# A change to a kernel

A Trainium2 kernel in Tile for eight cores. Each change is traced through the code before it is run; then its result is given, and at the end why.

## The inputs

From the reference program:

~~~python
D_MODEL = 1024
BATCH = 1
SEQ = 1024
DEPTH = 1
DEC_BATCH = 1
DEC_SEQ = 2048
PAST_LEN = 128
FOURIER_GROUPS = 4
FOURIER_GROUP_DIM = 128
FOURIER_WIDTH = FOURIER_GROUPS * FOURIER_GROUP_DIM
N_HEADS = 8
N_KV_HEADS = 2
HEAD_DIM = 64
ATTN_WIDTH = N_HEADS * HEAD_DIM
KV_WIDTH = N_KV_HEADS * HEAD_DIM
WINDOW = 128
BLOCK = 128
N_BUCKETS = 32
MAX_DISTANCE = 128
MIX_WIDTH = FOURIER_WIDTH + ATTN_WIDTH
IN_WIDTH = FOURIER_WIDTH + ATTN_WIDTH + 2 * KV_WIDTH
N_EXPERTS = 16
CAPACITY_FACTOR = 2
D_EXPERT = 1024
EPS = 1e-6
kernel_name = "hybrid_fnet_swa_ec_encoder"
_drawn_inputs = setup_float32
def setup_float32(seed: int = 0) -> dict:
    key = jax.random.key(0)
    ks = jax.random.split(key, 16)
    f32 = jnp.float32
    nrm = lambda k, shape, scale: jax.random.normal(k, shape, f32) * scale
    return {
        "x_prompt": nrm(ks[0], (BATCH, SEQ, D_MODEL), 1.0),
        "x_sample": nrm(ks[1], (DEC_BATCH, DEC_SEQ, D_MODEL), 1.0),
        "w_in": nrm(ks[2], (DEPTH, D_MODEL, IN_WIDTH), D_MODEL ** -0.5),
        "w_fourier": nrm(ks[3], (DEPTH, FOURIER_GROUPS, FOURIER_GROUP_DIM, FOURIER_GROUP_DIM), FOURIER_GROUP_DIM ** -0.5),
        "attn_sink": nrm(ks[4], (DEPTH, N_HEADS), 0.5),
        "rel_bias": nrm(ks[5], (N_BUCKETS, N_HEADS), 0.1),
        "w_out": nrm(ks[6], (DEPTH, MIX_WIDTH, D_MODEL), MIX_WIDTH ** -0.5),
        "norm_mix": 1.0 + nrm(ks[7], (DEPTH, D_MODEL), 0.02),
        "norm_ffn": 1.0 + nrm(ks[8], (DEPTH, D_MODEL), 0.02),
        "w_router": nrm(ks[9], (DEPTH, D_MODEL, N_EXPERTS), D_MODEL ** -0.5),
        "w_gate": nrm(ks[10], (DEPTH, N_EXPERTS, D_MODEL, D_EXPERT), D_MODEL ** -0.5),
        "w_up": nrm(ks[11], (DEPTH, N_EXPERTS, D_MODEL, D_EXPERT), D_MODEL ** -0.5),
        "w_down": nrm(ks[12], (DEPTH, N_EXPERTS, D_EXPERT, D_MODEL), D_EXPERT ** -0.5),
        "norm_final": 1.0 + nrm(ks[13], (D_MODEL,), 0.02),
    }
def setup_float32(seed=0):
    import zlib
    import numpy as np
    out = dict(_drawn_inputs(seed))
    spreads = {}
    factors = {'attn_sink': 8.0,
     'rel_bias': 5.646,
     'norm_mix': 4.055,
     'norm_ffn': 3.86,
     'norm_final': 2.745}
    for name, (base, spread) in spreads.items():
        noise = np.random.default_rng([zlib.crc32(name.encode()), seed]).standard_normal(out[name].shape)
        drawn = base * np.exp(spread * noise) if base else spread * noise
        out[name] = __import__('jax').numpy.asarray(drawn.astype(out[name].dtype))
    for name, factor in factors.items():
        out[name] = (out[name] * factor).astype(out[name].dtype)
    return out
def setup_inputs():
    return {k: jnp.asarray(v).astype(jnp.bfloat16) for k, v in setup_float32(0).items()}
~~~

## The kernel

This version passes the check below. Parts that the changes do not touch are left out, as marked.

~~~python
import ml_dtypes
import numpy as np
import concourse.bass as bass
import concourse.libnrt as libnrt
from concourse import mybir
from concourse.libnrt import PhysicalAddress
from concourse.kernels.custom_comms.operand import get_peer_info
BF = mybir.dt.bfloat16
F16 = mybir.dt.float16
F32 = mybir.dt.float32
U32 = mybir.dt.uint32
AF = mybir.ActivationFunctionType
ALU = mybir.AluOpType
AX = mybir.AxisListType
EPS = 1e-6
NEG = -1e30
GROUPS = [list(range(8))]
KM = 15
NIT = 6
SLO = -127.0
SHI = 1.0
def input_shard_spec():
    e = (None, ("core_a", "core_b", "hbm"), None, None)
    return {"w_gate": e, "w_up": e, "w_down": e}
def t5_bucket(rel):
    ret = np.where(rel > 0, 16, 0)
    n = np.abs(rel)
    large = 8 + (np.log(np.maximum(n, 1).astype(np.float32) / np.float32(8)) / np.float32(np.log(16.0)) * np.float32(8)).astype(np.int32)
    large = np.minimum(large, 15)
    return ret + np.where(n < 8, n, large)
def make_consts():
# ... lines 32 to 38 left out
    for core in range(8):
        for t in range(3):
            S, n1 = (1024, core) if t == 0 else (2048, 2 * core + t - 1)
            a = ang + 2 * np.pi * n1 * p[None, :] / S
            tw[core, :, t, 0] = np.cos(a)
            tw[core, :, t, 1] = np.sin(a)
# ... lines 45 to 48 left out
    a = 2 * np.pi * np.outer(R, R) / 8
    same = (q[:, None] == q[None, :]) / np.sqrt(8)
    d2[:, 0, 0] = np.cos(a) * same
    d2[:, 0, 1] = -np.sin(a) * same
    i2, R2, q8 = p // 64, (p // 8) % 8, p % 8
    n1 = 2 * R2 + i2
    a = 2 * np.pi * np.outer(n1, n1) / 16
    same = (q8[:, None] == q8[None, :]) / 4.0
    d2[:, 1, 0] = np.cos(a) * same
    d2[:, 1, 1] = -np.sin(a) * same
# ... lines 59 to 64 left out
    c["oneh"] = oh.astype(np.float16)
    L1 = (p[:, None] // 16 < p[None, :] // 16)
    Hs = (p[:, None] // 16 == p[None, :] // 16)
    Lq = Hs & (p[:, None] % 16 < p[None, :] % 16)
    c["pfx"] = np.concatenate([L1, Hs, Lq, np.ones((128, 128))], 1).astype(np.float16)
    c["iota"] = np.tile(np.arange(256), (128, 1)).astype(np.float16)
    vp = np.zeros((128, 2, 8, 4))
    vp[..., 0] = np.arange(8)[None, None, :]
    vp[..., 1] = p[:, None, None]
    vs = np.zeros((128, 2, 2, 8, 4))
    vs[..., 0] = 2 * np.arange(8)[None, None, None, :] + np.arange(2)[None, None, :, None]
    vs[..., 1] = p[:, None, None, None]
    c["val"] = np.concatenate([vp.reshape(128, -1), vs.reshape(128, -1)], 1).astype(np.float16)
    ed = np.zeros((8, 128, 4, 128), np.float32)
# ... lines 79 to 93 left out
def kernel(tc, ins, outs):
    nc = tc.nc
    C = make_consts()
    K = {n: nc.inline_tensor(a, name="cst_" + n) for n, a in C.items()}
    pid = nc.partition_id()
    xp, xs = ins["x_prompt"][0], ins["x_sample"][0]
    Hd = [nc.dram_tensor("h_p", [1024, 1024], F16), nc.dram_tensor("h_s", [2048, 1024], F16)]
    Pd = [[nc.dram_tensor("p_p", [1024, 1024], BF)],
          [nc.dram_tensor("p_s0", [2048, 512], BF), nc.dram_tensor("p_s1", [2048, 512], BF)]]
    bd = nc.dram_tensor("bias_d", [8, 512], BF)
    from contextlib import ExitStack
    ctx = ExitStack()
    ctx.enter_context(nc.allow_non_contiguous_dma(reason="small strided loads"))
    cp = ctx.enter_context(tc.sbuf_pool(name="cst", bufs=1))
    pb = ctx.enter_context(tc.sbuf_pool(name="mid", bufs=1))
    wg0 = ctx.enter_context(tc.sbuf_pool(name="wg0", bufs=1))
    psp = ctx.enter_context(tc.psum_pool(name="ps", bufs=8))
    def ps(shape, dt=F32):
        return psp.tile(shape, dt, tag="bank", name="bank")
    alt = [0]
    def evac(out, in_, eng=None):
        alt[0] += 1
        e = eng or ("v" if alt[0] % 2 else "s")
        if e == "v":
            return nc.vector.tensor_copy(out, in_)
        return nc.scalar.copy(out, in_)
    pacm = tc.sbuf_pool(name="ph1", bufs=1)
    pa = pacm.__enter__()
    def cload(pool, name, shape, dt, src=None, eng=None):
        t = pool.tile(shape, dt, name="c_" + name)
        (eng or nc.sync).dma_start(out=t[:], in_=K[name][:, :] if src is None else src)
        return t
    XS = [pa.tile([128, 8, 128], BF, name="XSp"), pa.tile([128, 8, 256], BF, name="XSs")]
    XC = [pa.tile([128, 8, 384], BF, name="XCp"), pa.tile([128, 8, 512], BF, name="XCs")]
    WI = pa.tile([128, 8, 1280], BF, name="WI")
    WG = WI[:].bitcast(F16)
    wi = ins["w_in"][0].rearrange("(k p) n -> p k n", p=128)
    def tload(dst, src):
        nc.sync.dma_start_transpose(out=dst, in_=src)
# ... lines 133 to 136 left out
    RB = pa.tile([33, 8], BF, name="RB")
# ... lines 138 to 140 left out
    gm = pa.tile([128, 8], BF, name="gm")
# ... lines 142 to 146 left out
    WF = pa.tile([128, 4, 128], BF, name="WF")
    nc.scalar.dma_start(out=WF[:], in_=ins["w_fourier"][0].rearrange("g c d -> c g d"))
    TW = pa.tile([128, 3, 3, 128], F16, name="TW")
# ... lines 150 to 152 left out
    sink = cp.tile([128, 8], BF, name="sink")
# ... lines 154 to 159 left out
    WO = pb.tile([128, 8, 1024], BF, name="WO", tag="big")
    nc.sync.dma_start(out=WO[:], in_=ins["w_out"][0].rearrange("(k p) n -> p k n", p=128))
    XR = cp.tile([128, 3, 1024], BF, name="XR")
# ... lines 163 to 165 left out
    GF = cp.tile([128, 1024], BF, name="GF")
    nc.sync.dma_start(out=GF[:], in_=ins["norm_ffn"][:, :].to_broadcast([128, 1024]))
    WR = cp.tile([128, 8, 16], BF, name="WR")
# ... lines 169 to 174 left out
    GL = cp.tile([128, 1024], BF, name="GL")
    nc.sync.dma_start(out=GL[:], in_=ins["norm_final"][:].unsqueeze(0).to_broadcast([128, 1024]))
    W = {}
    chain = []
    def bulk(out, in_):
        i = nc.sync.dma_start(out=out, in_=in_)
        if len(chain) >= 2:
            tc.add_manual_dep(i.ins, chain[-2].ins.name, mybir.DependencyInfo(mybir.DependencyClass.Sync, mybir.DependencyReason.DATA), reason="bulk loads in pairs")
        chain.append(i)
    def wload(pool, n, e):
        t = pool.tile([128, 8, 1024], BF, name=f"{n}{e}")
        src = ins["w_" + n][0, e].rearrange("(k p) n -> p k n", p=128)
        for c in range(0, 8, 2):
            bulk(t[:, c:c + 2, :], src[:, c:c + 2, :])
        W[n, e] = t
    wload(wg0, "gate", 0)
    Z = pa.tile([128, 512], BF, name="Z")
    nc.gpsimd.memset(Z[:], 0.0)
    for D, n in ((Pd[0][0], 16), (Pd[1][0], 16), (Pd[1][1], 16)):
        for c in range(0, 128, 32):
            bulk(D[:, :].flatten().rearrange("(p j f) -> p j f", p=128, j=n)[c:c + 32], Z[c:c + 32].unsqueeze(1).to_broadcast([32, n, 512]))
    epst = cp.tile([128, 1], F32, name="epst")
    nc.vector.memset(epst[:], EPS)
    mhalf = cp.tile([128, 1], F32, name="mhalf")
    nc.vector.memset(mhalf[:], -0.5)
    onesb = pa.tile([128, 128], BF, name="onesb")
    nc.vector.memset(onesb[:], 1.0 / 1024)
    gmf = pa.tile([128, 8], F32, name="gmf")
    nc.vector.tensor_copy(gmf[:], gm[:])
    sinkf = cp.tile([128, 8], F32, name="sinkf")
    nc.vector.tensor_scalar(sinkf[:], sink[:], -1.0, None, ALU.mult)
    pt = ps([8, 512])
    nc.tensor.matmul(pt[:], lhsT=RB[:, :], rhs=oneh[:, :], start=True, stop=True)
    bsb = pa.tile([8, 512], BF, name="bsb")
    nc.vector.tensor_copy(bsb[:], pt[:])
    nc.gpsimd.dma_start(out=bd[:, :], in_=bsb[:])
    B1 = pb.tile([128, 8, 384], BF, name="B1", tag="g6", bufs=2)
    src = bd[:, :]
    BQ = pa.tile([128, 8, 384], BF, name="BQ", tag="SQ", bufs=2)
    nc.gpsimd.dma_start(out=BQ[:], in_=bass.AP(tensor=src.tensor, offset=src.offset, ap=[[1, 128], [512, 8], [1, 384]]))
    CW = pa.tile([128, 4, 256], F16, name="CW")
    RBC = {}
    RTC = {}
    def stats(nm, X, n, tok):
        pt = ps([128, n])
        nt = n // 128
        if tok:
            pt2 = ps([128, 2 * nt])
        for kh in range(2):
            SQ = pa.tile([128, 4, n], BF, name="SQ" + nm, tag="SQ", bufs=2)
            nc.vector.tensor_tensor(SQ[:, 0:2], X[:, 4 * kh:4 * kh + 2], X[:, 4 * kh:4 * kh + 2], ALU.mult)
            nc.scalar.activation(SQ[:, 2:4], X[:, 4 * kh + 2:4 * kh + 4], AF.Square)
            for k in range(4):
                nc.tensor.matmul(pt[:], lhsT=onesb[:], rhs=SQ[:, k, :], start=kh == 0 and k == 0, stop=kh == 1 and k == 3)
            if tok:
                for t in range(nt):
                    for k in range(4):
                        nc.tensor.matmul(pt2[:, kh * nt + t:kh * nt + t + 1], lhsT=SQ[:, k, t * 128:(t + 1) * 128], rhs=onesb[:, 0:1], start=k == 0, stop=k == 3)
        r = pa.tile([128, n], F32, name="rb" + nm)
        nc.scalar.activation(r[:], pt[:], AF.Ln, bias=epst[:])
        nc.scalar.activation(r[:], r[:], AF.Exp, scale=-0.5)
        RBC[nm] = r
        if tok:
            r = pa.tile([128, nt], F32, name="rt" + nm)
            nc.vector.tensor_copy(r[:], pt2[:, 0:nt])
            nc.vector.tensor_tensor(r[:], r[:], pt2[:, nt:2 * nt], ALU.add)
            nc.scalar.activation(r[:], r[:], AF.Ln, bias=epst[:])
            nc.scalar.activation(r[:], r[:], AF.Exp, scale=-0.5)
            RTC[nm] = r
    stats("s0", XS[0], 128, False)
    stats("c0", XC[0], 384, True)
    for k in range(8):
        if k % 4 == 3:
            nc.gpsimd.tensor_scalar(WG[:, k, :], WI[:, k, :], gmf[:, k:k + 1], 1.0, ALU.mult, ALU.mult)
        else:
            nc.vector.tensor_scalar(WG[:, k, :], WI[:, k, :], gmf[:, k:k + 1], None, ALU.mult)
    for s in range(2):
        pt = ps([128, 512])
        nc.tensor.matmul(pt[:], lhsT=dft[:, s * 128:(s + 1) * 128], rhs=WF[:].rearrange("p g d -> p (g d)"), start=True, stop=True)
        evac(CW[:, :, s * 128:(s + 1) * 128], pt[:].rearrange("p (g d) -> p g d", g=4))
    for h in range(8):
        pt = ps([128, 384])
        nc.tensor.matmul(pt[:], lhsT=flip[:], rhs=BQ[:, h, :], start=True, stop=True)
        evac(B1[:, h, :], pt[:])
    Y = pb.tile([128, 3, 2, 512], F16, name="Y", tag="g6", bufs=2)
    def fourier(seq):
        n = 128 * (1 + seq)
        zfT = pa.tile([128, 4, n], F16, name=f"zfT{seq}")
        for m in range(4):
            pt = ps([128, n])
            for k in range(8):
                nc.tensor.matmul(pt[:], lhsT=WG[:, k, m * 128:(m + 1) * 128], rhs=XS[seq][:, k, :], start=k == 0, stop=k == 7)
            nc.vector.tensor_tensor(zfT[:, m, :], pt[:], RBC[f"s{seq}"][:], ALU.mult)
        for t in range(seq, 1 + 2 * seq):
            l = t - seq
            UV = pa.tile([128, 2, 4, 128], F16, name="UV", tag="UV", bufs=2)
            for gh in range(2):
                pt = ps([128, 2, 2, 128])
                for g2 in range(2):
                    g = gh * 2 + g2
                    nc.tensor.matmul(pt[:, g2].rearrange("p a b -> p (a b)"), lhsT=zfT[:, g, l * 128:(l + 1) * 128], rhs=CW[:, g, :], start=True, stop=True)
                evac(UV[:, :, gh * 2:gh * 2 + 2, :], pt[:].rearrange("p g v d -> p v g d"))
            u = UV[:, 0].rearrange("p g d -> p (g d)")
            v = UV[:, 1].rearrange("p g d -> p (g d)")
            pr = ps([128, 512])
            nc.tensor.matmul(pr[:], lhsT=TW[:, t, 0], rhs=u, start=True, stop=False)
            nc.tensor.matmul(pr[:], lhsT=TW[:, t, 2], rhs=v, start=False, stop=True)
            pi = ps([128, 512])
            nc.tensor.matmul(pi[:], lhsT=TW[:, t, 0], rhs=v, start=True, stop=False)
            nc.tensor.matmul(pi[:], lhsT=TW[:, t, 1], rhs=u, start=False, stop=True)
            evac(Y[:, t, 0, :], pr[:])
            evac(Y[:, t, 1, :], pi[:])
    qT, kT, V = {}, {}, {}
    def qkv(seq):
        nq, nk = (128, 384) if seq == 0 else (256, 512)
        X, rb, rt = XC[seq], RBC[f"c{seq}"], RTC[f"c{seq}"]
        qT[seq] = pb.tile([128, 4, nq], F16, name=f"qT{seq}", tag="g4", bufs=4)
        KV = pb.tile([128, 3, nk], F16, name=f"KV{seq}", tag="g4", bufs=4)
        kT[seq] = (KV[:, 0, :], KV[:, 2, :])
        V[seq] = KV[:, 1, :].rearrange("p (t d) -> p t d", d=128)
        pt = ps([128, nk])
        for k in range(8):
            nc.tensor.matmul(pt[:], lhsT=WG[:, k, 1024:1152], rhs=X[:, k, :], start=k == 0, stop=k == 7)
        nc.vector.tensor_tensor(kT[seq][0], pt[:], rb[:], ALU.mult)
        nc.scalar.copy(KV[0:64, 2, :], KV[64:128, 0, :])
        nc.scalar.copy(KV[64:128, 2, :], KV[0:64, 0, :])
        for m in range(4):
            pt = ps([128, nq])
            for k in range(8):
                nc.tensor.matmul(pt[:], lhsT=WG[:, k, 512 + m * 128:640 + m * 128], rhs=X[:, k, 128:128 + nq], start=k == 0, stop=k == 7)
            nc.vector.scalar_tensor_tensor(qT[seq][:, m, :], pt[:], 0.125, rb[:, 128:128 + nq], ALU.mult, ALU.mult)
        for t in range(nk // 128):
            pt = ps([128, 128])
            for k in range(8):
                nc.tensor.matmul(pt[:], lhsT=X[:, k, t * 128:(t + 1) * 128], rhs=WG[:, k, 1152:1280], start=k == 0, stop=k == 7)
            nc.scalar.activation(V[seq][:, t, :], pt[:], AF.Copy, scale=rt[:, t:t + 1])
    A = [pb.tile([128, 1, 8, 64], F16, name="Ap"), pb.tile([128, 2, 8, 64], F16, name="As")]
    def attend(seq):
        heads = [(b, h) for b in range(1 + seq) for h in range(8)]
        st = {}
        blk = {}
        def score(i):
            b, h = heads[i]
            if h == 0:
                nm = cp.tile([128, 8], F32, name="nm", tag="nm", bufs=2)
                den = cp.tile([128, 8], F32, name="den", tag="den", bufs=2)
                blk[b] = (nm, den)
            nm, den = blk[b]
            m, par, s = h // 2, h % 2, h // 4
            rows = slice(64 * par, 64 * par + 64)
            ed = {(0, 0): [(0, 0), (1, 256)], (1, 0): [(2, 0)], (1, 1): [(3, 256)]}[seq, b]
            sp = ps([128, 384])
            nc.tensor.matmul(sp[:], lhsT=qT[seq][rows, m, b * 128:(b + 1) * 128], rhs=kT[seq][s ^ par][rows, b * 128:b * 128 + 384], start=True, stop=False)
            for j, (v, c) in enumerate(ed):
                nc.tensor.matmul(sp[:, c:c + 128], lhsT=ident[:], rhs=edge[:, v, :], start=False, stop=j == len(ed) - 1)
            tt = pb.tile([128, 384], F32, name="tt", tag="tt", bufs=3)
            nc.vector.tensor_tensor_reduce(tt[:], sp[:], B1[:, h, :], -1.0, sinkf[:, h:h + 1], ALU.add, ALU.min, accum_out=nm[:, h:h + 1])
            P = pb.tile([128, 384], F16, name="P", tag="P", bufs=4)
            nc.scalar.activation(P[:], tt[:], AF.Exp, bias=nm[:, h:h + 1], scale=-1.0, accum_out=den[:, h:h + 1])
            st[i] = P
        def trans(i):
            P = st.pop(i)
            tp = ps([128, 3, 128], F16)
            for j in range(3):
                nc.tensor.transpose(tp[:, j, :], P[:, j * 128:(j + 1) * 128], ident[:])
            PT = pb.tile([128, 3, 128], F16, name="PT", tag="PT", bufs=3)
            evac(PT[:], tp[:], "s" if i % 8 in (1, 4, 6) else "v")
            st[i, "t"] = PT
        def apply(i):
            b, h = heads[i]
            s = h // 4
            PT = st.pop((i, "t"))
            if h == 0:
                blk[b, "o"] = ps([128, 8, 64])
            op = blk[b, "o"]
            for j in range(3):
                nc.tensor.matmul(op[:, h, :], lhsT=PT[:, j, :], rhs=V[seq][:, b + j, s * 64:s * 64 + 64], start=j == 0, stop=j == 2)
            if h == 7:
                nm, den = blk[b]
                ex = cp.tile([128, 8], F32, name="ex", tag="ex", bufs=2)
                nc.vector.tensor_tensor(ex[:], nm[:], sinkf[:], ALU.subtract)
                nc.scalar.activation(ex[:], ex[:], AF.Exp)
                nc.vector.tensor_tensor(den[:], den[:], ex[:], ALU.add)
                nc.vector.reciprocal(den[:], den[:])
                nc.vector.tensor_tensor(A[seq][:, b], op[:], den[:].unsqueeze(2).to_broadcast([128, 8, 64]), ALU.mult)
        for i in range(len(heads) + 4):
            if i < len(heads):
                score(i)
            if 2 <= i < len(heads) + 2:
                trans(i - 2)
            if i >= 4:
                apply(i - 4)
            yield
    YR = {}
    AR = {}
    def send_y(cc, sem, seq):
        if seq == 0:
            return cc.remote_dma_broadcast_einops(YR[0][:], Y[:, 0].rearrange("p r f -> p (r f)"), remote_sem=sem, rearrange="R (S q) f -> S (R q) f")
        n = 0
        for i in range(2):
            n += cc.remote_dma_broadcast_einops(YR[1][64 * i:64 * i + 64], Y[:, 1 + i].rearrange("p r f -> p (r f)"), remote_sem=sem, rearrange="R (S G q) f -> S (R q) G f", sizes={"G": 2})
        return n
    def send_a(cc, sem, seq):
        return cc.remote_dma_broadcast_einops(AR[seq][:], A[seq][:].rearrange("p t h d -> p (t h d)"), remote_sem=sem, rearrange="R (S q) f -> S (R q) f")
    def send(seq):
        YR[0] = pb.tile([128, 1024], F16, name="YRp")
        AR[0] = pb.tile([128, 512], F16, name="ARp")
        with tc.collective(replica_groups=GROUPS, shared_outs=[YR[seq][:], AR[seq][:]], sems=2, stream=f"s{seq}") as cc:
            s0, s1 = cc.sems
            i0 = send_y(cc, s0, seq)
            i1 = send_a(cc, s1, seq)
            cc.wait_inc(s0, i0, acquire=[YR[seq][:]])
            cc.wait_inc(s1, i1, acquire=[AR[seq][:]])
    X1 = cp.tile([128, 3, 1024], F32, name="X1")
    SL = cp.tile([128, 3, 2, 16], F32, name="SL")
    ssx = cp.tile([128, 3, 2], F32, name="ssx")
    RS = [cp.tile([128, 8, 2, 2], F32, name="RSp"), cp.tile([128, 8, 4, 2], F32, name="RSs")]
    H2 = {}
    def rstd_of(ss, out):
        nc.gpsimd.tensor_scalar(out, ss, 1.0 / 1024, EPS, ALU.mult, ALU.add)
        nc.gpsimd.tensor_tensor(out, out, mhalf[:], ALU.pow)
    MTs, PJ = {}, {}
    def warm(n):
        pt = ps([128, 512])
        for _ in range(n):
            nc.tensor.matmul(pt[:], lhsT=ident[:], rhs=WO[:, 0, 0:512], start=True, stop=True)
    def mid_y(seq):
        nt = 1 + seq
        N = 128 * nt
        MT = pb.tile([128, 8, N], F16, name="MT", tag="MT")
        MTs[seq] = MT
        for m in range(4):
            pt = ps([128, N])
            for G in range(nt):
                if seq == 0:
                    o = pt[:]
                    ys = [YR[0][:, r * 512 + m * 128:r * 512 + m * 128 + 128] for r in range(2)]
                    ds = [d2[:, r * 128:(r + 1) * 128] for r in range(2)]
                else:
                    o = pt[:].rearrange("p (x q) -> p x q", q=16)[:, :, 8 * G:8 * G + 8]
                    ys = [YR[1][:, G, r * 512 + m * 128:r * 512 + m * 128 + 128] for r in range(2)]
                    ds = [d2[:, 256 + r * 128:256 + (r + 1) * 128].rearrange("p (x q) -> p x q", q=8) for r in range(2)]
                for r in range(2):
                    nc.tensor.matmul(o, lhsT=ys[r], rhs=ds[r], start=r == 0, stop=r == 1)
            evac(MT[:, m, :], pt[:])
            if m % 2:
                yield
        for i in range(nt):
            for n in range(2):
                pt = ps([128, 512])
                for k in range(4):
                    nc.tensor.matmul(pt[:], lhsT=MT[:, k, i * 128:(i + 1) * 128], rhs=WO[:, k, n * 512:(n + 1) * 512], start=k == 0, stop=False)
                nc.tensor.matmul(pt[:], lhsT=ident[:], rhs=XR[:, seq + i, n * 512:(n + 1) * 512], start=False, stop=False)
                PJ[seq, i, n] = pt
                yield
    def mid_a(seq):
        nt = 1 + seq
        MT = MTs[seq]
        for i in range(nt):
            pt = ps([128, 4, 128], F16)
            for k in range(4):
                nc.tensor.transpose(pt[:, k, :], AR[seq][:, i * 512 + k * 128:i * 512 + (k + 1) * 128], ident[:])
            nc.scalar.copy(MT[:, 4:6, i * 128:(i + 1) * 128], pt[:, 0:2])
            nc.vector.tensor_copy(MT[:, 6:8, i * 128:(i + 1) * 128], pt[:, 2:4])
        yield
        for i in range(nt):
            t = seq + i
            for n in range(2):
                pt = PJ[seq, i, n]
                c = slice(n * 512, (n + 1) * 512)
                for k in range(4, 8):
                    nc.tensor.matmul(pt[:], lhsT=MT[:, k, i * 128:(i + 1) * 128], rhs=WO[:, k, c], start=False, stop=k == 7)
                junk = pb.tile([128, 512], BF, name="junk_s", tag="junk")
                nc.scalar.activation(junk[:], pt[:], AF.Square, accum_out=ssx[:, t, n:n + 1])
                yield
            rs = cp.tile([128, 1], F32, name="rsx", tag="rsx", bufs=2)
            nc.vector.tensor_tensor(rs[:], ssx[:, t, 0:1], ssx[:, t, 1:2], ALU.add)
            nc.scalar.activation(rs[:], rs[:], AF.Ln, bias=epst[:], scale=1.0 / 1024)
            nc.scalar.activation(rs[:], rs[:], AF.Exp, scale=-0.5)
            H2[t] = cp.tile([128, 1024], F16, name="H2", tag="H2", bufs=2)
            for n in range(2):
                c = slice(n * 512, (n + 1) * 512)
                nc.vector.scalar_tensor_tensor(H2[t][:, c], PJ[seq, i, n][:], rs[:], GF[:, c], ALU.mult, ALU.mult)
            yield
        hTs = []
        for i in range(nt):
            t = seq + i
            pt = ps([128, 8, 128], F16)
            for k in range(8):
                nc.tensor.transpose(pt[:, k, :], H2[t][:, k * 128:(k + 1) * 128], ident[:])
            hT = pb.tile([128, 8, 128], F16, name="h2T", tag="h2T", bufs=2)
            evac(hT[:, 0:4], pt[:, 0:4], "s")
            evac(hT[:, 4:8], pt[:, 4:8], "v")
            hTs.append(hT)
            yield
        shs = []
        for i in range(nt):
# ... lines 472 to 475 left out
            mx = cp.tile([128, 1], F32, name="lmx", tag="lmx", bufs=2)
            nc.vector.reduce_max(mx[:], lg[:], axis=AX.X)
            sh = cp.tile([128, 16], F32, name="lsh", tag="lsh", bufs=2)
            nc.vector.tensor_scalar(sh[:], lg[:], mx[:], None, ALU.subtract)
            e = cp.tile([128, 16], F32, name="lex", tag="lex", bufs=2)
            sm = cp.tile([128, 1], F32, name="lsm", tag="lsm", bufs=2)
            nc.scalar.activation(e[:], sh[:], AF.Exp, accum_out=sm[:])
            ls = cp.tile([128, 1], F32, name="lls", tag="lls", bufs=2)
            nc.scalar.activation(ls[:], sm[:], AF.Ln)
            shs.append((sh, e, sm, ls))
            yield
        for i in range(nt):
            for n in range(2):
                nc.scalar.copy(X1[:, seq + i, n * 512:(n + 1) * 512], PJ[seq, i, n][:])
        for i in range(nt):
            t = seq + i
            sh, e, sm, ls = shs[i]
            nc.vector.reciprocal(sm[:], sm[:])
            nc.vector.tensor_scalar(SL[:, t, 1, :], e[:], sm[:], None, ALU.mult)
            nc.vector.tensor_scalar(SL[:, t, 0, :], sh[:], ls[:], -100.0, ALU.subtract, ALU.max)
        yield
    def send_rs(cc, sem, seq):
        nt = 1 + seq
        return cc.remote_dma_broadcast_einops(RS[seq][:], SL[:, seq:seq + nt].rearrange("p t v (S e) -> p (t v) S e", S=8), remote_sem=sem, rearrange="R p t S e -> S p R t e")
    def send_h(cc, sem, seq):
        nt = 1 + seq
        n = 0
        for i in range(nt):
            o = Hd[seq][:, :].rearrange("(r t p) f -> t r p f", r=8, t=nt)[i]
            n += cc.remote_dma_broadcast_einops(o, H2[seq + i][:], remote_sem=sem, repeat="R p f -> S R p f")
        return n
    GT, IX = {}, {}
    p3 = cp
    def topk(seq):
# ... lines 510 to 513 left out
        s = p3.tile([128, 2, ncol], F32, name="s" + n)
        nc.vector.tensor_copy(s[:].rearrange("p e (t r) -> p e t r", t=nt), RS[seq][:].rearrange("p r (t v) e -> p e t r v", v=2)[:, :, :, :, 0])
        lo = p3.tile([128, 2], F32, name="lo" + n)
        nc.vector.memset(lo[:], SLO)
        hi = p3.tile([128, 2], F32, name="hi" + n)
        T = [p3.tile([128, KM], F32, name=f"T{e}", tag=f"T{e}") for e in range(2)]
        base = p3.tile([128, 2, KM], F32, name="base", tag="base")
        M = [p3.tile([128, KM, ncol], F16, name=f"M{e}", tag=f"M{e}") for e in range(2)]
        cnt = [p3.tile([128, KM], F32, name=f"cnt{e}", tag=f"cnt{e}") for e in range(2)]
        mst = p3.tile([128, 2], F32, name="mst", tag="mst")
        def stp(it):
            return steps[:, it * 2 * KM:(it + 1) * 2 * KM].rearrange("p (e m) -> p e m", e=2)
        for e in range(2):
            nc.vector.tensor_scalar(T[e][:], stp(0)[:, e], SLO, None, ALU.add)
        for it in range(NIT):
            step = float(np.float32((SHI - SLO) / (KM + 1) ** (it + 1)))
            for e in range(2):
                nc.vector.tensor_tensor(M[e][:], s[:, e].unsqueeze(1).to_broadcast([128, KM, ncol]), T[e][:].unsqueeze(2).to_broadcast([128, KM, ncol]), ALU.is_ge)
            if it < NIT - 1:
                nc.vector.tensor_tensor(base[:], stp(it + 1), lo[:].unsqueeze(2).to_broadcast([128, 2, KM]), ALU.add)
            yield
            pts = [ps([128, KM, ncol]) for e in range(2)]
            for e in range(2):
# ... lines 537 to 544 left out
            nc.vector.scalar_tensor_tensor(lo[:], mst[:], step, lo[:], ALU.mult, ALU.add)
        nc.vector.tensor_scalar(hi[:], lo[:], step, None, ALU.add)
        sel = p3.tile([128, 2, 2, ncol], F16, name="sel" + n)
        inc = p3.tile([128, 2, 2, ncol], F32, name="inc" + n)
        ge = p3.tile([128, 2, ncol], F32, name="ge" + n)
# ... lines 550 to 554 left out
        exc = p3.tile([128, 2, 2, ncol], F16, name="exc" + n)
        nc.vector.tensor_tensor(exc[:], inc[:], sel[:], ALU.subtract)
        tot = p3.tile([128, 4], F16, name="tot" + n)
        nc.vector.tensor_copy(tot[:], inc[:].rearrange("p a e c -> p (a e) c")[:, :, ncol - 1])
        yield
        pt = ps([128, 4 * ncol + 4])
        nc.tensor.matmul(pt[:, 4 * ncol:4 * ncol + 4], lhsT=pfx[:, 384:512], rhs=tot[:], start=True, stop=True)
# ... lines 562 to 565 left out
        pos = p3.tile([128, 4 * ncol + 4], F32, name="pos" + n)
# ... lines 567 to 578 left out
        gx = p3.tile([128, 2, ncol], F32, name="gx" + n)
        nc.vector.tensor_copy(gx[:].rearrange("p e (t r) -> p e t r", t=nt), RS[seq][:].rearrange("p r (t v) e -> p e t r v", v=2)[:, :, :, :, 1])
        nc.vector.tensor_copy(vt[:, :, :, 2], gx[:])
        nc.vector.tensor_tensor(vt[:, :, :, 3], gx[:], vt[:, :, :, 2], ALU.subtract)
        yield
        npool = 2 * seq
        ohp = {}
        for e in range(2):
            for c in range(ncol - npool, ncol):
                oh = pb.tile([128, cap], F16, name="ohp", tag="P", bufs=4)
                nc.gpsimd.tensor_scalar(oh[:], iota[:, 0:cap], pe[:, e, c:c + 1], 0.0, ALU.is_equal, ALU.add)
                ohp[e, c] = oh
        for e in range(2):
            pts = [ps([128, 4]) for _ in range(nt)]
            for c in range(ncol):
                if (e, c) in ohp:
                    oh = ohp[e, c]
                else:
                    oh = p3.tile([128, cap], F16, name="oh", tag="oh", bufs=4)
                    nc.vector.tensor_scalar(oh[:], iota[:, 0:cap], pe[:, e, c:c + 1], None, ALU.is_equal)
                for q in range(nt):
                    nc.tensor.matmul(pts[q][:], lhsT=oh[:, q * 128:(q + 1) * 128], rhs=vt[:, e, c, :], start=c == 0, stop=c == ncol - 1)
                if c % 8 == 7:
                    yield
            for q in range(nt):
                g4 = p3.tile([128, 4], F32, name=f"g4_{seq}{e}{q}")
                nc.vector.tensor_copy(g4[:], pts[q][:])
                ix = p3.tile([128, 1], U32, name=f"ix_{seq}{e}{q}")
                nc.vector.scalar_tensor_tensor(ix[:], g4[:, 0:1], 128.0, g4[:, 1:2], ALU.mult, ALU.add)
                gt = p3.tile([128, 1], F32, name=f"gt_{seq}{e}{q}")
                nc.vector.tensor_tensor(gt[:], g4[:, 2:3], g4[:, 3:4], ALU.add)
                IX[seq, e, q] = ix
                GT[seq, e, q] = gt
            gather(seq, e)
    HT = {}
    XT = {}
    XE = []
    def gather(seq, e):
        if not XE:
            XE.extend(pb.tile([128, 3, 1024], F16, name="XE", tag="g6", bufs=2) for _ in range(2))
        for q in range(1 + seq):
            i = {(0, 0, 0): 0, (0, 1, 0): 1, (1, 0, 0): 2, (1, 0, 1): 3, (1, 1, 0): 4, (1, 1, 1): 5}[seq, e, q]
            xe = XE[i // 3][:, i % 3, :]
            nc.gpsimd.indirect_dma_start(out=xe, out_offset=None, in_=Hd[seq][:, :], in_offset=bass.IndirectOffsetOnAxis(ap=IX[seq, e, q][:, 0:1], axis=0))
            XT[seq, e, q] = xe
    def gateup(seq, e):
        nt = 1 + seq
        N = 128 * nt
        xT = pb.tile([128, 8, N], F16, name="xT", tag="g4", bufs=4)
        for q in range(nt):
            xe = XT[seq, e, q]
            pt = ps([128, 8, 128], F16)
            for k in range(8):
                nc.tensor.transpose(pt[:, k, :], xe[:, k * 128:(k + 1) * 128], ident[:])
            evac(xT[:, 0:4, q * 128:(q + 1) * 128], pt[:, 0:4], "s")
            evac(xT[:, 4:8, q * 128:(q + 1) * 128], pt[:, 4:8], "v")
        hT = pb.tile([128, 8, N], BF, name="hidT", tag="g4", bufs=4)
        pend = []
        def act(f, pg, pu):
            sg = pb.tile([128, N], F32, name="sg", tag="tt", bufs=3)
            nc.scalar.activation(sg[:], pg[:], AF.Silu)
            nc.vector.tensor_tensor(hT[:, f, :], sg[:], pu[:], ALU.mult)
        HT[seq, e] = hT
        yield
        for f in range(8):
            pg = ps([128, N])
            for k in range(8):
                nc.tensor.matmul(pg[:], lhsT=W["gate", e][:, k, f * 128:(f + 1) * 128], rhs=xT[:, k, :], start=k == 0, stop=k == 7)
            yield
            pu = ps([128, N])
            for k in range(8):
                nc.tensor.matmul(pu[:], lhsT=W["up", e][:, k, f * 128:(f + 1) * 128], rhs=xT[:, k, :], start=k == 0, stop=k == 7)
            if pend:
                act(*pend.pop())
            pend.append((f, pg, pu))
            yield
        act(*pend.pop())
    def down(seq, e, half):
        w = 1024 if seq == 0 else 512
        prev = None
        for q in range(1 + seq):
            if seq == 0:
                ye = pb.tile([128, w], BF, name="ye", tag="junk")
            else:
                ye = pb.tile([128, w], BF, name="ye", tag="P", bufs=4)
            for n in range(w // 512):
                pt = ps([128, 512])
                c = half * 512 + n * 512
                for f in range(8):
                    nc.tensor.matmul(pt[:], lhsT=HT[seq, e][:, f, q * 128:(q + 1) * 128], rhs=W["down", e][:, f, c:c + 512], start=f == 0, stop=f == 7)
                nc.scalar.activation(ye[:, n * 512:n * 512 + 256], pt[:, 0:256], AF.Copy, scale=GT[seq, e, q][:])
                nc.vector.tensor_scalar(ye[:, n * 512 + 256:(n + 1) * 512], pt[:, 256:512], GT[seq, e, q][:], None, ALU.mult)
            i = nc.gpsimd.indirect_dma_start(out=Pd[seq][half][:, :], out_offset=bass.IndirectOffsetOnAxis(ap=IX[seq, e, q][:, 0:1], axis=0), in_=ye[:], in_offset=None, compute_op=ALU.add)
            if prev is not None:
                tc.declare_no_dep(i.ins, prev.ins, reason="one expert's slots name distinct rows")
            prev = i
            yield
    def partials(cc, sems, seq, half, MO):
        nt = 1 + seq
        D = Pd[seq][half][:, :]
        for t in range(nt):
            if seq == 0:
                inc = cc.remote_dma_broadcast_einops(MO[:, t], D, remote_sem=sems[t], rearrange="R (S p) f -> S p R f")
            else:
                inc = cc.remote_dma_broadcast_einops(MO[:, t], D.rearrange("(S t p) f -> t S p f", S=8, t=nt)[t], remote_sem=sems[t], rearrange="R S p f -> S p R f")
            cc.wait_inc(sems[t], inc, acquire=[MO[:, t]])
    def fold(seq, half, MO, t):
        w = 1024 // (1 + seq)
        for n in range(w // 512):
            pt = ps([128, 512])
            for r in range(8):
                nc.tensor.matmul(pt[:], lhsT=ident[:], rhs=MO[:, t, r, n * 512:(n + 1) * 512], start=r == 0, stop=r == 7)
            c = half * 512 + n * 512
            nc.vector.tensor_tensor(X1[:, seq + t, c:c + 512], X1[:, seq + t, c:c + 512], pt[:], ALU.add)
            junk = pb.tile([128, 512], BF, name="junk3", tag="junk")
            nc.scalar.activation(junk[:], X1[:, seq + t, c:c + 512], AF.Square, accum_out=ssf[:, seq + t, c // 512:c // 512 + 1])
    ssf = cp.tile([128, 3, 2], F32, name="ssf")
    def final(t):
        rs = cp.tile([128, 1], F32, name="rsf", tag="rsx", bufs=2)
        nc.vector.tensor_tensor(rs[:], ssf[:, t, 0:1], ssf[:, t, 1:2], ALU.add)
        rstd_of(rs[:], rs[:])
        FO = cp.tile([128, 1024], BF, name="FO", tag="H2", bufs=2)
        nc.vector.scalar_tensor_tensor(FO[:], X1[:, t, :], rs[:], GL[:], ALU.mult, ALU.mult)
        return FO
    def store(t, F, r):
        if t == 0:
            o = outs[0][0].rearrange("(h S q) d -> S h q d", h=8, S=8)[r]
        else:
            o = outs[1][0].rearrange("(h i S q) d -> i S h q d", h=8, i=2, S=8)[t - 1, r]
        (nc.scalar if r % 2 and t == 2 else nc.sync).dma_start(out=o, in_=F[:, r, :])
    def to_rank0(cc, sem, F, FO, waits=()):
        for arm in tc.SwitchCoreId([mybir.EngineType.Pool]):
            r = arm.logical % 8
            pas = [PhysicalAddress.from_phys(libnrt.logical_to_physical_core_id(arm.logical - r + q, arm.node_id_4), node_id=arm.node_id_4) for q in range(8)]
            pi = get_peer_info(arm.pa, pas[0])
            cc.remote_dma(F[:, r, :], FO[:], remote_sem=sem, pid=pi.peer_pid, routing_id=pi.peer_routing_id, dma_engine_mask=pi.peer_dma_mask)
            if r == 0:
                n = sum(bin(get_peer_info(q, pas[0]).peer_dma_mask).count("1") for q in pas)
                for sw, Fw in waits:
                    cc.wait_inc(sw, n, acquire=[Fw[:]])
    def run(g, n=None):
        c = 0
        while n is None or c < n:
            try:
                next(g)
            except StopIteration:
                return False
            c += 1
        return True
    def lim(g, n):
        for _ in range(n):
            if not run(g, 1):
                return
            yield
    def weave(*gs):
        live = [[g, a, 0.0] for g, a in gs]
        while live:
            for it in list(live):
                it[2] += it[1]
                while it[2] >= 1:
                    it[2] -= 1
                    if not run(it[0], 1):
                        live.remove(it)
                        break
    fourier(0)
    qkv(0)
    run(attend(0))
    send(0)
    stats("s1", XS[1], 256, False)
    stats("c1", XC[1], 512, True)
    fourier(1)
    qkv(1)
    pacm.__exit__(None, None, None)
    pw = ctx.enter_context(tc.sbuf_pool(name="pw", bufs=1, reuse_waits="tile"))
    wload(pw, "up", 0)
    wload(pw, "down", 0)
    for n in ("gate", "up", "down"):
        wload(pw, n, 1)
    ET = mybir.EngineType
    with tc.manual_schedule(engines={ET.PE, ET.DVE, ET.Activation, ET.Pool}):
        YR[1] = pb.tile([128, 2, 1024], F16, name="YRs", tag="g4", bufs=4)
        AR[1] = pb.tile([128, 1024], F16, name="ARs")
        with tc.collective(replica_groups=GROUPS, shared_outs=[YR[1][:], AR[1][:], RS[0][:], RS[1][:], Hd[0][:, :], Hd[1][:, :]], sems=6, stream="s1") as cc:
            sy, sa, sr0, sh0, sr1, sh1 = cc.sems
            ny = send_y(cc, sy, 1)
            at = attend(1)
            def mid0():
                yield from mid_y(0)
                yield from mid_a(0)
            mi = mid0()
            run(at, 4)
            while run(mi, 1):
                run(at, 1)
            nr0 = send_rs(cc, sr0, 0)
            run(at)
            na = send_a(cc, sa, 1)
            nh0 = send_h(cc, sh0, 0)
            cc.wait_inc(sy, ny, acquire=[YR[1][:]])
            cc.wait_inc(sr0, nr0, acquire=[RS[0][:]])
            tk = topk(0)
            weave((mid_y(1), 1.0), (lim(tk, 3), 0.5))
            warm(4)
            cc.wait_inc(sa, na, acquire=[AR[1][:]])
            run(mid_a(1))
            nr1 = send_rs(cc, sr1, 1)
            cc.wait_inc(sh0, nh0, acquire=[Hd[0][:, :]])
            run(tk, 5)
            warm(6)
            while run(tk, 1):
                warm(4)
            nh1 = send_h(cc, sh1, 1)
            g0 = gateup(0, 0)
            run(g0, 3)
            cc.wait_inc(sr1, nr1, acquire=[RS[1][:]])
            cc.wait_inc(sh1, nh1, acquire=[Hd[1][:, :]])
            def moe0():
                yield from g0
                yield from gateup(0, 1)
                yield from down(0, 0, 0)
                yield from down(0, 1, 0)
            weave((topk(1), 1.0), (moe0(), 2.0))
    if True:
        run(gateup(1, 0))
        MP = pb.tile([128, 1, 8, 1024], BF, name="MP", tag="big")
        with tc.collective(replica_groups=GROUPS, shared_outs=[MP[:]], sems=1, stream="s0") as cc:
            partials(cc, cc.sems, 0, 0, MP)
        fold(0, 0, MP, 0)
        FO = final(0)
        FP = pb.tile([128, 8, 1024], BF, name="FP", tag="big")
        with tc.collective(replica_groups=GROUPS, shared_outs=[FP[:]], sems=1, stream="s0") as cc:
            inc = cc.remote_dma_broadcast_einops(FP[:], FO[:], remote_sem=cc.sems[0], repeat="R p f -> S p R f")
            cc.wait_inc(cc.sems[0], inc, acquire=[FP[:]])
        for r in range(8):
            store(0, FP, r)
        run(gateup(1, 1))
        MO = [pw.tile([128, 2, 8, 512], BF, name="MO", tag=t) for t in ("gate1", "up0")]
        F = [wg0.tile([128, 8, 1024], BF, name="F1", tag="gate0"), pw.tile([128, 8, 1024], BF, name="F2", tag="up1")]
        for f in F:
            nc.gpsimd.memset(f[:, 0:4], 0.0)
            nc.vector.memset(f[:, 4:8], 0.0)
        with tc.collective(replica_groups=GROUPS, shared_outs=[MO[0][:], MO[1][:], F[0][:], F[1][:]], sems=6, stream="s1") as cc:
            run(down(1, 0, 0))
            run(down(1, 1, 0))
            partials(cc, cc.sems[0:2], 1, 0, MO[0])
            run(down(1, 0, 1))
            run(down(1, 1, 1))
            partials(cc, cc.sems[2:4], 1, 1, MO[1])
            for t in range(2):
                fold(1, 0, MO[0], t)
            for t in range(2):
                fold(1, 1, MO[1], t)
                FO = final(1 + t)
                to_rank0(cc, cc.sems[4 + t], F[t], FO, [] if t == 0 else [(cc.sems[4 + q], F[q]) for q in range(2)])
        for t in range(2):
            for r in range(8):
                store(1 + t, F[t], r)
    ctx.close()
~~~

## The check

Each version is built for the chip and then run in the instruction-level simulator with its race detector on. The run must end, and the outputs must be finite and agree with the reference within bounds. A version can fail by a data race, a semaphore race, a deadlock, NaN or inf, wrong values, a read of memory that it has not written, or a refusal by the build. The simulator fills memory that was never written with NaN and refuses most reads of bytes that still belong to an earlier tile. Tile gives a tile its slot at its first write; tiles of one tag take their slots in the order in which the code first writes them, while other ready work may be reordered; a deadlock over slots is found when the kernel is built.

## Change 1, to the kernel above

~~~diff
--- before.py
+++ after.py
@@ -208,7 +208,7 @@
     bsb = pa.tile([8, 512], BF, name="bsb")
     nc.vector.tensor_copy(bsb[:], pt[:])
     nc.gpsimd.dma_start(out=bd[:, :], in_=bsb[:])
-    B1 = pb.tile([128, 8, 384], BF, name="B1", tag="g6", bufs=2)
+    B1 = pb.tile([128, 8, 384], BF, name="B1", tag="b1")
     src = bd[:, :]
     BQ = pa.tile([128, 8, 384], BF, name="BQ", tag="SQ", bufs=2)
     nc.gpsimd.dma_start(out=BQ[:], in_=bass.AP(tensor=src.tensor, offset=src.offset, ap=[[1, 128], [512, 8], [1, 384]]))
@@ -256,7 +256,7 @@
         pt = ps([128, 384])
         nc.tensor.matmul(pt[:], lhsT=flip[:], rhs=BQ[:, h, :], start=True, stop=True)
         evac(B1[:, h, :], pt[:])
-    Y = pb.tile([128, 3, 2, 512], F16, name="Y", tag="g6", bufs=2)
+    Y = pb.tile([128, 3, 2, 512], F16, name="Y", tag="yy")
     def fourier(seq):
         n = 128 * (1 + seq)
         zfT = pa.tile([128, 4, n], F16, name=f"zfT{seq}")
@@ -298,16 +298,19 @@
         nc.vector.tensor_tensor(kT[seq][0], pt[:], rb[:], ALU.mult)
         nc.scalar.copy(KV[0:64, 2, :], KV[64:128, 0, :])
         nc.scalar.copy(KV[64:128, 2, :], KV[0:64, 0, :])
+        yield
         for m in range(4):
             pt = ps([128, nq])
             for k in range(8):
                 nc.tensor.matmul(pt[:], lhsT=WG[:, k, 512 + m * 128:640 + m * 128], rhs=X[:, k, 128:128 + nq], start=k == 0, stop=k == 7)
             nc.vector.scalar_tensor_tensor(qT[seq][:, m, :], pt[:], 0.125, rb[:, 128:128 + nq], ALU.mult, ALU.mult)
+            yield
         for t in range(nk // 128):
             pt = ps([128, 128])
             for k in range(8):
                 nc.tensor.matmul(pt[:], lhsT=X[:, k, t * 128:(t + 1) * 128], rhs=WG[:, k, 1152:1280], start=k == 0, stop=k == 7)
             nc.scalar.activation(V[seq][:, t, :], pt[:], AF.Copy, scale=rt[:, t:t + 1])
+            yield
     A = [pb.tile([128, 1, 8, 64], F16, name="Ap"), pb.tile([128, 2, 8, 64], F16, name="As")]
     def attend(seq):
         heads = [(b, h) for b in range(1 + seq) for h in range(8)]
@@ -357,13 +360,13 @@
                 nc.vector.tensor_tensor(den[:], den[:], ex[:], ALU.add)
                 nc.vector.reciprocal(den[:], den[:])
                 nc.vector.tensor_tensor(A[seq][:, b], op[:], den[:].unsqueeze(2).to_broadcast([128, 8, 64]), ALU.mult)
-        for i in range(len(heads) + 4):
+        for i in range(len(heads) + 5):
             if i < len(heads):
                 score(i)
-            if 2 <= i < len(heads) + 2:
-                trans(i - 2)
-            if i >= 4:
-                apply(i - 4)
+            if 3 <= i < len(heads) + 3:
+                trans(i - 3)
+            if i >= 5:
+                apply(i - 5)
             yield
     YR = {}
     AR = {}
@@ -444,7 +447,7 @@
                 c = slice(n * 512, (n + 1) * 512)
                 for k in range(4, 8):
                     nc.tensor.matmul(pt[:], lhsT=MT[:, k, i * 128:(i + 1) * 128], rhs=WO[:, k, c], start=False, stop=k == 7)
-                junk = pb.tile([128, 512], BF, name="junk_s", tag="junk")
+                junk = pb.tile([128, 512], BF, name="junk_s", tag="tt", bufs=3)
                 nc.scalar.activation(junk[:], pt[:], AF.Square, accum_out=ssx[:, t, n:n + 1])
                 yield
             rs = cp.tile([128, 1], F32, name="rsx", tag="rsx", bufs=2)
@@ -615,7 +618,9 @@
     XE = []
     def gather(seq, e):
         if not XE:
-            XE.extend(pb.tile([128, 3, 1024], F16, name="XE", tag="g6", bufs=2) for _ in range(2))
+            XE.append(pb.tile([128, 3, 1024], F16, name="XE0", tag="yy"))
+        if seq == 1 and e == 0:
+            XE.append(pb.tile([128, 3, 1024], F16, name="XE1", tag="b1"))
         for q in range(1 + seq):
             i = {(0, 0, 0): 0, (0, 1, 0): 1, (1, 0, 0): 2, (1, 0, 1): 3, (1, 1, 0): 4, (1, 1, 1): 5}[seq, e, q]
             xe = XE[i // 3][:, i % 3, :]
@@ -666,6 +671,8 @@
                 c = half * 512 + n * 512
                 for f in range(8):
                     nc.tensor.matmul(pt[:], lhsT=HT[seq, e][:, f, q * 128:(q + 1) * 128], rhs=W["down", e][:, f, c:c + 512], start=f == 0, stop=f == 7)
+                    if f == 3:
+                        yield
                 nc.scalar.activation(ye[:, n * 512:n * 512 + 256], pt[:, 0:256], AF.Copy, scale=GT[seq, e, q][:])
                 nc.vector.tensor_scalar(ye[:, n * 512 + 256:(n + 1) * 512], pt[:, 256:512], GT[seq, e, q][:], None, ALU.mult)
             i = nc.gpsimd.indirect_dma_start(out=Pd[seq][half][:, :], out_offset=bass.IndirectOffsetOnAxis(ap=IX[seq, e, q][:, 0:1], axis=0), in_=ye[:], in_offset=None, compute_op=ALU.add)
@@ -741,54 +748,52 @@
                         live.remove(it)
                         break
     fourier(0)
-    qkv(0)
+    run(qkv(0))
     run(attend(0))
     send(0)
     stats("s1", XS[1], 256, False)
     stats("c1", XC[1], 512, True)
     fourier(1)
-    qkv(1)
-    pacm.__exit__(None, None, None)
-    pw = ctx.enter_context(tc.sbuf_pool(name="pw", bufs=1, reuse_waits="tile"))
-    wload(pw, "up", 0)
-    wload(pw, "down", 0)
-    for n in ("gate", "up", "down"):
-        wload(pw, n, 1)
     ET = mybir.EngineType
     with tc.manual_schedule(engines={ET.PE, ET.DVE, ET.Activation, ET.Pool}):
-        YR[1] = pb.tile([128, 2, 1024], F16, name="YRs", tag="g4", bufs=4)
+        YR[1] = pb.tile([128, 2, 1024], F16, name="YRs")
         AR[1] = pb.tile([128, 1024], F16, name="ARs")
         with tc.collective(replica_groups=GROUPS, shared_outs=[YR[1][:], AR[1][:], RS[0][:], RS[1][:], Hd[0][:, :], Hd[1][:, :]], sems=6, stream="s1") as cc:
             sy, sa, sr0, sh0, sr1, sh1 = cc.sems
             ny = send_y(cc, sy, 1)
-            at = attend(1)
             def mid0():
                 yield from mid_y(0)
                 yield from mid_a(0)
-            mi = mid0()
-            run(at, 4)
+            mi, qk = mid0(), qkv(1)
+            run(qk, 1)
+            weave((qk, 1.0), (lim(mi, 8), 1.0))
+            pacm.__exit__(None, None, None)
+            pw = ctx.enter_context(tc.sbuf_pool(name="pw", bufs=1, reuse_waits="tile"))
+            wload(pw, "up", 0)
+            wload(pw, "down", 0)
+            for n in ("gate", "up", "down"):
+                wload(pw, n, 1)
+            at = attend(1)
+            run(at, 2)
             while run(mi, 1):
                 run(at, 1)
             nr0 = send_rs(cc, sr0, 0)
-            run(at)
-            na = send_a(cc, sa, 1)
             nh0 = send_h(cc, sh0, 0)
             cc.wait_inc(sy, ny, acquire=[YR[1][:]])
             cc.wait_inc(sr0, nr0, acquire=[RS[0][:]])
+            cc.wait_inc(sh0, nh0, acquire=[Hd[0][:, :]])
             tk = topk(0)
-            weave((mid_y(1), 1.0), (lim(tk, 3), 0.5))
-            warm(4)
+            run(at, 2)
+            weave((at, 1.0), (tk, 1.0))
+            na = send_a(cc, sa, 1)
+            run(mid_y(1))
+            g0 = gateup(0, 0)
+            run(g0, 4)
             cc.wait_inc(sa, na, acquire=[AR[1][:]])
             run(mid_a(1))
             nr1 = send_rs(cc, sr1, 1)
-            cc.wait_inc(sh0, nh0, acquire=[Hd[0][:, :]])
-            run(tk, 5)
-            warm(6)
-            while run(tk, 1):
-                warm(4)
             nh1 = send_h(cc, sh1, 1)
-            g0 = gateup(0, 0)
-            run(g0, 3)
+            run(g0, 4)
             cc.wait_inc(sr1, nr1, acquire=[RS[1][:]])
             cc.wait_inc(sh1, nh1, acquire=[Hd[1][:, :]])
             def moe0():
@@ -796,7 +801,7 @@
                 yield from gateup(0, 1)
                 yield from down(0, 0, 0)
                 yield from down(0, 1, 0)
-            weave((topk(1), 1.0), (moe0(), 2.0))
+            weave((topk(1), 1.0), (moe0(), 2.5))
     if True:
         run(gateup(1, 0))
         MP = pb.tile([128, 1, 8, 1024], BF, name="MP", tag="big")
~~~

### Trace

1. The diff, hunk by hunk.
- B1 moves from tag g6 (two slots) to tag b1; Y moves to tag yy.
- `qkv` becomes a generator with 1 + 4 + 4 yields.
- `attend` lags become 3 for `trans` and 5 for `apply` (tags P, PT, bank).
- `junk_s` moves from tag junk to tag tt.
- `gather`: XE0 on yy, XE1 on b1.
- `down` yields at f == 3, inside an open accumulation.
- Main part: qkv(1), the `pacm` exit and the `wload` calls move into the manual schedule. YRs leaves g4 for a slot of its own. The sends, waits and topk(0) are reordered; the `warm` calls go; the weave rate becomes 2.5.

2. yy and b1. Y is 3·2·512·2 = 6144 bytes and XE0 3·1024·2 = 6144. XE0 is first written by `gather(0, 0)`. Y's last reader is `ny = send_y(cc, sy, 1)`, issued earlier, so the slot comes free. XE1 is first written in topk(1), after `weave((at, 1.0), (tk, 1.0))` has ended the last read of B1. Index 2, for (1,0,0), goes to XE[0]; 3 to 5 go to XE[1], appended at seq 1, e 0, before use. No fault.

3. `attend` slots. Does score(i) find a P slot? At i = 3, P0, P1 and P2 are live and P3 takes the fourth; trans(0) then frees P0. At i = 10, P7 to P9 are live plus P10. At i = 15 it is the same. The last trip is i = 20 for 16 heads: apply(15). PT: trans(2) at i = 5 makes three live, then apply(0) frees one. The bufs are 4 and 3, so both fit exactly. topk(0) shares the weave, but `npool = 2 * seq` is 0, so no ohp competes for P.

4. tt. The slot is 384·4 = 1536 bytes, and junk_s needs 512·2 = 1024. Its only access is the Square that writes it, so it frees at once.

5. g4. Order: qT0, KV0, qT1, KV1, then xT(0,0), hidT(0,0), xT(0,1), hidT(0,1). The first two new tiles reuse slots dead since attend(0), the next two those dead after attend(1). xT(1,0) takes a slot freed by gateup(0,0). No cycle.

6. PSUM banks. The tightest place is `run(g0, 4)` before `run(mid_a(1))`. The fourth yield leaves pg0, pu0 and pg1 held, since act(0) comes only after pu1. mid_y(1) holds PJ for 2 tiles × 2 halves = 4. That is 7 of 8. mid_a(1) allocates its transpose banks one at a time, each emptied by copies written right after, so one bank suffices. Lines 472 to 475 are left out, so the logits bank count is not shown; their consumer `reduce_max` follows at once. In the weave of topk(1) and moe0, gateup holds up to 4 and topk about 2 or 3. The yield at f == 3 holds one open bank, and other matmuls go to other banks, so its accumulation is untouched. In the weave of qk and mi: PJ holds 2 plus passing banks. No deadlock shown.

7. `lim(mi, 8)`. mid_y(0) yields 2 + 2 times; mid_a(0) yields at transposes (5), halves (6, 7) and H2 (8). The three left run in `while run(mi, 1)`, so `at` has done 2 + 3 trips; two more follow. SL is complete before `send_rs`, and H2[0] before `send_h`. mid_a(0) has then released both PJ banks.

8. Semaphores. Each of sy, sa, sr0, sh0, sr1 and sh1 still has one send group and one wait with its own count. `cc.wait_inc(sh0...)` now precedes topk(0), whose gathers read Hd[0]. sr0's wait precedes topk's reads of RS[0], sy's precedes mid_y(1), sa's precedes mid_a(1), and sr1 and sh1 precede topk(1). Every core sends before it waits, so no cycle among cores.

9. The moved exit. qkv(1) reads WG, XC, RBC and RTC in the ph1 pool. The weave exhausts qk before `pacm.__exit__`, and mid_y/mid_a read no ph1 tile among printed lines. The loads into pw then wait on ph1's tiles. Order is right.

10. Space. YRs adds 2·1024·2 = 4096 bytes with nothing given back: g4 stays four slots of 4096 (hidT is 8·256·2), and junk keeps 2048 for ye. Does it fit?
- mid: big 16384; b1 + yy 12288; g4 16384; Ap + As 3072; tt 4608; P 4·1024 = 4096; PT 2304; YRp 2048; ARp 1024; YRs 4096; ARs 2048; MT 4096; h2T 4096; junk 2048. Sum 78592.
- wg0 16384; pw 5·16384 = 81920 (larger than ph1).
- These give 176896.
- cst, printed: XR 6144, GF 2048, GL 2048, WR 256, X1 12288, SL 384, RS 384, H2 4096, small ones about 600: roughly 28200.
- topk tiles, also in cst: oh 2048, M 960, and the others about 2600: about 5600 or a little less.

11. Running total: about 210700 before constants. Constants read after ph1 is gone must live in cst or mid: ident 256, edge 4·128·2 = 1024, d2 512·2 = 1024, pfx 512·2 = 1024, iota 256·2 = 512, that is 3840. This gives about 214500, without steps, whose allocation line is left out. The Trainium skill puts usable SBUF at about 208 KiB per partition, 224 less the 16 KiB DMA-descriptor scratch: 212992 bytes. The excess is at least about 1.5 KB, likely 2.5 to 3.5 KB. The earlier kernel, 4096 lower, comes to roughly 210400 to 212000, which fits with little left, in agreement with a passing build.

12. Could the sum be too high? If the suffix n in topk did not differ by sequence, some 800 bytes would go; padding of small tiles and the unseen tiles would offset that. The shared tags (FO on H2, MP and FP on big, MO and F2 on pw tags) are counted once. The weak point is whether the usable figure is exactly 208 KiB in this build.

13. Weighing. Slots, banks, semaphores and data order all close; the riskiest of them is the 7-of-8 bank hold in step 6, closed by the immediate evacuations. The one open finding is the space sum: the 4096 bytes of `YR[1] = pb.tile([128, 2, 1024], F16, name="YRs")` would push the total past the usable SBUF, and the build would be expected to refuse it. Should the limit be somewhat higher, the version would be expected to pass.

Verdict before the run: the build refuses it (chance of passing: 45 in 100).

### Result

The version was refused by the build.

~~~text
ValueError: Not enough space for pool "pw" with 80 kb per partition, max_allocated=0 in MemoryType.SB. There was 76.15625 kb per partition left
Pool allocated at kernel.py:843
~~~

## Trying a fix

Steps 10, 11 and 13 found this fault: YRs costs 4096 bytes more. The message gives 80 kb for "pw" against 76.15625 kb left, so 3936 bytes are missing. The repair must free that much; g4 already has slots of YRs's size.

~~~diff
--- before.py
+++ after.py
@@ -757,5 +757,5 @@
     ET = mybir.EngineType
     with tc.manual_schedule(engines={ET.PE, ET.DVE, ET.Activation, ET.Pool}):
-        YR[1] = pb.tile([128, 2, 1024], F16, name="YRs")
+        YR[1] = pb.tile([128, 2, 1024], F16, name="YRs", tag="g4", bufs=4)
         AR[1] = pb.tile([128, 1024], F16, name="ARs")
         with tc.collective(replica_groups=GROUPS, shared_outs=[YR[1][:], AR[1][:], RS[0][:], RS[1][:], Hd[0][:, :], Hd[1][:, :]], sems=6, stream="s1") as cc:
~~~

Returning 4096 bytes leaves 160 spare. The g4 order becomes qT0, KV0, YRs, qT1, KV1, xT(0,0), hidT(0,0). KV1 needs one slot dead since attend(0), xT(0,0) the other; hidT(0,0) comes after attend(1) and mid_y(1), so a slot is free. The remaining risk is a fault that the space refusal hid, such as the pool exchange inside the collective or the held PSUM banks. Passing is more likely than not. Chance of passing: 76 in 100.

The patched version passed the check.

The run confirms that the pools fit and that no second fault lay behind; nothing ran on a chip. The patch cures the overflow and gives up only the slot of YRs's own. "qT0, KV0, YRs, qT1, KV1" is false: each KV is written before its qT. So "KV1 needs one slot dead since attend(0)" is false too: KV1 can take the unused fourth slot, and it is qT1 that needs a slot dead since attend(0).

## Why change 1 failed

Rule: a pool opened later must fit in what the pools still open leave, and a tile whose tag (by default its name) no other tile of its pool uses takes a slot of its own for the life of that pool. "pw" asks for all its space at once, five tiles `[128, 8, 1024]` in BF.

Before the change, `tag="g4", bufs=4` on this tile kept it inside slots already counted for the qT, KV, xT and hidT tiles. The patch restores that tag and cures the overflow for the check.

On a chip. The build refuses this version, so no program exists and nothing reaches a chip.

The trace in hindsight. The forecast was right, by the right cause. Steps 10 and 11 decided it, through "YRs adds 2·1024·2 = 4096 bytes with nothing given back".

Step 11 is off: "likely 2.5 to 3.5 KB" was really 3936 bytes, and the kernel 4096 lower, put at "roughly 210400 to 212000", in fact ends 160 bytes under the limit, which is 212832 if the limit is 212992.

Step 5 is off: "Order: qT0, KV0, qT1, KV1" reverses each pair, since the product into `kT[seq][0]` writes KV before the `m` loop writes qT; its conclusion stands. Step 1's "1 + 4 + 4 yields" holds for seq 1 only: with `nk` at 384, `qkv(0)` yields 1 + 4 + 3 times, which changes nothing later.

Steps 11 and 12 leaned on left-out tiles and an assumed limit; step 6 on left-out lines 472 to 475. The runs settle that the failing version does not fit and that the patched version does. They do not print the total limit, so they do not show whether it is exactly 208 KiB.

To carry over. When a change takes a tile off a shared tag and gives it a slot of its own, add its bytes to the pool, less what the old tag's slots lose in count or size, and compare what the open pools then leave with the space that each later pool needs.
